# A change to a kernel

A Trainium2 kernel in Tile. Each change is traced through the code before it is run; then its result is given, and at the end why.

## The inputs

From the reference program:

~~~python
D_MODEL = 1024
BATCH = 1
SEQ = 256
DEPTH = 2
DEC_BATCH = 8
DEC_SEQ = 8
PAST_LEN = 2048
PAGE_SIZE = 128
GLA_HEADS = 4
GLA_DK = D_MODEL // 8
GLA_DV = D_MODEL // 4
GLA_GATE_RANK = 16
GLA_GATE_NORM = 16.0
GLA_CHUNK = 64
RWKV_HEAD = 64
RWKV_HEADS = D_MODEL // RWKV_HEAD
RWKV_WIDTH = RWKV_HEADS * RWKV_HEAD
RWKV_DECAY_LORA = 64
RWKV_A_LORA = 64
RWKV_G_LORA = 128
RWKV_GN_EPS = 64e-5
LRU_WIDTH = D_MODEL
LRU_BLOCKS = 8
LRU_BLOCK = LRU_WIDTH // LRU_BLOCKS
LRU_C = 8.0
CONV_W = 4
SSD_INNER = D_MODEL
SSD_HEADDIM = 64
SSD_HEADS = SSD_INNER // SSD_HEADDIM
SSD_GROUPS = 2
SSD_STATE = 128
SSD_CHUNK = 64
SSD_CONV_CH = SSD_INNER + 2 * SSD_GROUPS * SSD_STATE
D_FF = -(-8 * D_MODEL // (3 * 256)) * 256
NORM_EPS = 1e-6
GLA_COLS = 2 * GLA_HEADS * GLA_DK + 2 * GLA_HEADS * GLA_DV + GLA_GATE_RANK
RWKV_COLS = 3 * RWKV_WIDTH + RWKV_DECAY_LORA + RWKV_A_LORA + RWKV_G_LORA
IN0 = GLA_COLS + RWKV_COLS
MIX0 = GLA_HEADS * GLA_DV + RWKV_WIDTH
~~~

The reference program's inputs, by name, type and shape:

~~~text
x_prompt: float32 [1, 256, 1024]
x_sample: float32 [8, 8, 1024]
state_gla: float32 [8, 4, 128, 256]
state_rwkv: float32 [8, 16, 64, 64]
state_rwkv_shift: float32 [8, 3328]
state_lru: float32 [8, 1024]
state_lru_conv: float32 [8, 3, 1024]
state_ssd: float32 [8, 16, 64, 128]
state_ssd_conv: float32 [8, 3, 1536]
w_in0: float32 [1024, 6416]
gla_w_a2: float32 [16, 512]
gla_b_a: float32 [512]
gla_g_norm: float32 [256]
rwkv_mu: float32 [3328]
rwkv_w0: float32 [1024]
rwkv_w2: float32 [64, 1024]
rwkv_a0: float32 [1024]
rwkv_a2: float32 [64, 1024]
rwkv_g2: float32 [128, 1024]
rwkv_k_k: float32 [1024]
rwkv_k_a: float32 [1024]
rwkv_r_k: float32 [16, 64]
rwkv_ln_w: float32 [1024]
rwkv_ln_b: float32 [1024]
w_out0: float32 [2048, 1024]
w_in1: float32 [1024, 4624]
lru_conv_w: float32 [4, 1024]
lru_conv_b: float32 [1024]
lru_w_r: float32 [8, 128, 128]
lru_b_r: float32 [8, 128]
lru_w_i: float32 [8, 128, 128]
lru_b_i: float32 [8, 128]
lru_lambda: float32 [1024]
ssd_conv_w: float32 [4, 1536]
ssd_conv_b: float32 [1536]
ssd_dt_bias: float32 [16]
ssd_a_log: float32 [16]
ssd_d: float32 [16]
ssd_norm_w: float32 [1024]
w_out1: float32 [2048, 1024]
g_mix: float32 [2, 1024]
g_ffn: float32 [2, 1024]
w_ffn_gate: float32 [2, 1024, 2816]
w_ffn_up: float32 [2, 1024, 2816]
w_ffn_down: float32 [2, 2816, 1024]
g_final: float32 [1024]
~~~

## The kernel

This version passes the check below. Parts that the changes do not touch are left out, as marked.

~~~python
import math
from contextlib import ExitStack
import concourse.bass as bass
import concourse.tile as tile
from concourse import mybir
from concourse._compat import with_exitstack
from concourse.masks import make_identity
F32 = mybir.dt.float32
F32R = mybir.dt.float32r
I32 = mybir.dt.int32
AF = mybir.ActivationFunctionType
OP = mybir.AluOpType
AX = mybir.AxisListType
PSUM = bass.MemoryType.PSUM
P = 128
D = 1024
KD = 8
NP_ = 256
NS = 64
NT = 320
NB = 8
DFF = 2816
KF = DFF // P
R0 = 3088
GAMMA = math.exp(-0.5)
LNEXP = "natural_log_exp_and_others"
class Net:
    def __init__(self, ctx, tc, A, O):
        self.ctx, self.tc, self.nc, self.A, self.O = ctx, tc, tc.nc, A, O
        self.n = 0
        self.cst = ctx.enter_context(tc.tile_pool(name="cst", bufs=1))
        self.wp = ctx.enter_context(tc.tile_pool(name="wp", bufs=1))
        self.xp = ctx.enter_context(tc.tile_pool(name="xp", bufs=1))
        self.sp = ctx.enter_context(tc.tile_pool(name="sp", bufs=1))
        self.ps = ctx.enter_context(tc.tile_pool(name="ps", bufs=1, space=PSUM))
        self.dr = ctx.enter_context(tc.tile_pool(name="dr", bufs=1, space=bass.MemoryType.DRAM))
        self.NSP = 8
        self.dq = self.nc.sync
# ... lines 39 to 42 left out
    def t(self, pool, shape, tag, bufs=1, dt=F32):
        return pool.tile(list(shape), dt, name=self.nm(tag), tag=tag, bufs=bufs)
    def acc(self):
        return self.t(self.ps, [P, 512], "acc", self.NACC)
    def mx(self):
        return self.t(self.ps, [P, 512], "mx", self.NMX)
# ... lines 49 to 57 left out
    def act(self, out, in_, f, scale=1.0, bias=None):
        if bias is None:
            self.nc.scalar.activation(out, in_, f, scale=scale)
        else:
            self.nc.scalar.activation(out, in_, f, scale=scale, bias=bias)
    def tt(self, out, a, b, op, eng=None):
        (eng or self.nc.vector).tensor_tensor(out, a, b, op=op)
    def stt(self, out, a, s, b, op0, op1):
        self.nc.vector.scalar_tensor_tensor(out, a, s, b, op0=op0, op1=op1)
    def mm(self, out, l, r, start=True, stop=True):
        self.nc.tensor.matmul(out, l, r, start=start, stop=stop)
    def tr(self, out, in_):
        k = in_.shape[0]
        self.nc.tensor.transpose(out, in_, self.ident[:k, :k])
# ... lines 72 to 74 left out
    def consts(self):
        nc, c = self.nc, self.cst
        self.ident = self.t(c, [P, P], "ident")
        make_identity(nc, self.ident)
        self.one = self.t(c, [P, 1], "one")
        nc.gpsimd.memset(self.one, 1.0)
        self.ones = self.t(c, [P, P], "ones")
        nc.gpsimd.memset(self.ones, 1.0)
        self.eps = {}
        for v in (1e-6, 1e-5, 64e-5):
# ... lines 85 to 90 stand in the diff
        raw = self.t(pool, [rows, P], tag + "r")
        at, r = {}, 0
        for name, ap, n in specs:
            self.dq.dma_start(out=raw[r:r + n, :], in_=ap)
            at[name] = (r, n)
            r += n
        ps = self.mx()
        self.tr(ps[:, :rows], raw[:rows, :])
        col = self.t(pool, [P, rows], tag + "c")
        nc.vector.tensor_copy(col, ps[:, :rows])
        return {k: col[:, a:a + n] for k, (a, n) in at.items()}
    def split(self, src):
        s = self.t(self.sp, [P, 2, NT], "sp", self.NSP, F32R)
        self.act(s[:, 0, :], src, AF.Copy)
        self.tt(s[:, 1, :], src, s[:, 0, :].bitcast(F32), OP.subtract)
        return s
    def wload(self, w, r0, nk, c0, nc_):
        raw = self.t(self.wp, [P, 8, P], "wraw", 3)
        hi = self.t(self.wp, [P, 8, P], "whi", 2, F32R)
        lo = self.t(self.wp, [P, 8, P], "wlo", 2, F32R)
# ... lines 111 to 115 left out
    def lin(self, acc, w, r0, xs, c0, nc_=P, start=True, stop=True):
        n = len(xs)
        for k0 in range(0, n, 8):
            nk = min(8, n - k0)
            hi, lo = self.wload(w, r0 + k0 * P, nk, c0, nc_)
            for k in range(nk):
                x = xs[k0 + k]
                a = start and k0 + k == 0
                z = stop and k0 + k == n - 1
                o = acc[:nc_, :NT]
                self.mm(o, hi[:, k, :nc_], x[:, 0, :], a, False)
                self.mm(o, hi[:, k, :nc_], x[:, 1, :], False, False)
                self.mm(o, lo[:, k, :nc_], x[:, 0, :], False, z)
    def rstd(self, sq, n, eps, out):
        ps = self.mx()
        for i, s in enumerate(sq):
# ... lines 132 to 187 stand in the diff
                hid.append(z)
            for m in range(KD):
                ad = self.acc()
                self.lin(ad, wd, 0, hid, m * P)
# ... lines 192 to 203 left out
    def final(self, g):
        nc, O = self.nc, self.O
        with self.tc.tile_pool(name="fin", bufs=1) as p:
            ssum = self.t(p, [P, NT], "nsum", 1)
            for c in range(KD):
                if c == 0:
                    self.act(ssum, self.x[:, c, :], AF.Square)
                else:
                    sq = self.t(p, [P, NT], "nsq", 2)
# ... lines 213 to 234 left out
    def masks0(self, pool):
# ... lines 236 to 252 left out
        nc.gpsimd.memset(bo, 0.0)
        for b in (0, 64):
            nc.gpsimd.memset(bo[b:b + 64, b:b + 64], 1.0)
        self.bones = bo
        self.eye = self.t(pool, [P, 32, 8], "eye")
        e1 = self.t(self.sp, [P, 640], "sp", self.NSP)[:, :256].rearrange("p (s c) -> p s c", c=8)
        for d, e in enumerate((self.eye, e1)):
            nc.gpsimd.memset(e, 0.0)
            for r in range(0, P, 32):
                x = e[r:r + 32]
                self.sel(x, [[1, 32], [-1, 8]], -16 * (r // 64) - 8 * d, 0, 1.0, OP.not_equal)
                self.sel(x, [[0, 32], [0, 8]], -16 if d else 15, 1 if d else -1)
        self.tt(self.eye, self.eye, e1, OP.add, nc.gpsimd)
        self.rst = self.t(pool, [P, NT], "rst")
        nc.gpsimd.memset(self.rst, 1.0)
        nc.gpsimd.memset(self.rst[:, 0:NP_:64], 0.0)
# ... lines 269 to 285 stand in the diff
                sp.append((n, A['rwkv_' + n].rearrange("(n p) -> n p", p=P), 8))
# ... lines 287 to 293 stand in the diff
            self.omu = self.t(p, [P, 26], "omu")
            nc.vector.tensor_scalar(self.omu, p0['mu'], -1.0, 1.0, op0=OP.mult, op1=OP.add)
            self.hw0, self.ha0, self.hka, self.oka = (self.t(p, [P, 8], n) for n in ("hw0", "ha0", "hka", "oka"))
# ... lines 297 to 325 stand in the diff
            self.lora, self.sgl = lora, sg
            mix, gla = [], []
            parts = getattr(self, 'parts', 'rwkv gla out')
            G = self.gla_front(h, W)
            q = self.rwkv_front(0, h, W)
            for i in range(4):
# ... lines 332 to 334 left out
                gla += self.gla_head(i, G, h, W)
            self.shift_out()
            if hasattr(self, 'dbg'):
                for i, t in enumerate(gla):
                    nc.sync.dma_start(out=self.dbg[i * P:(i + 1) * P, :], in_=t)
                for i, t in enumerate(mix):
                    nc.sync.dma_start(out=self.dbg[1024 + i * P:1024 + (i + 1) * P, :], in_=t)
# ... lines 342 to 359 stand in the diff
    def vp(self):
        return self.t(self.m0, [P, 384], "vp", 2)
    def b2(self):
        return self.t(self.m0, [P, 512], "b2", 5)
    def rwkv_front(self, quarter, h, W):
        q = type("Quarter", (), {})()
        q.n = quarter
        t = lambda tag, w, n=1: self.t(self.m0, [P, 2, w], tag, n)
        q.AR = t("AR", 640).rearrange("p m (c a t) -> p m c a t", c=5, a=2)
        q.BKt = t("BKt", 640).rearrange("p m (c k) -> p m c k", c=5)
        q.SV = t("SV", 640).rearrange("p m (c k) -> p m c k", c=5)
        q.G = t("G", 640).rearrange("p m (c h t) -> p m c h t", c=5, h=2)
        q.GA = self.t(self.m0, [P, 64, 32], "GA", 1)
        q.GS = self.t(self.m0, [P, 2, 2, 64], "GS", 1)
        q.BV = t("BV", 320).rearrange("p m (c v) -> p m c v", c=5)
        q.bv = self.bv[:, 2 * quarter:2 * quarter + 2]
        q.wc = t("wc", 12)
        kr = [self.f1(), self.f1()]
# ... lines 378 to 386 stand in the diff
            self.mm(z[:, :NT], self.bones, sq)
            self.nc.vector.tensor_scalar(kn[:, i, :], z[:, :NT], 1e-24, None, op0=OP.max)
        self.act(kn, kn, AF.Ln)
        self.act(kn, kn, AF.Exp, -0.5)
        for i in range(2):
            self.rwkv_pair(q, quarter * 2 + i, i, h, W, kr[i], kn[:, i, :])
# ... lines 393 to 397 left out
        return self.rwkv_norm(q)
    def rwkv_pair(self, q, m, i, h, W, kr, kn):
        nc, p0 = self.nc, self.p0
        col = lambda n: p0[n][:, m:m + 1]
        c5 = lambda ap: ap.rearrange("p (c t) -> p c t", t=64)
        r = self.f1()
        vp = self.vp()
# ... lines 405 to 413 stand in the diff
        self.dq.dma_start(out=wa[64:128], in_=self.A['rwkv_a2'][:, cs])
        z = self.mx()
        self.mm(z[:, :NT], wa[0:64], self.lora[0:64])
        sg = self.f1()
        self.act(sg, z[:, :NT], AF.Tanh, 0.5, self.hw0[:, m:m + 1])
        nc.vector.tensor_scalar(sg, sg, 0.5, 0.5, op0=OP.mult, op1=OP.add)
        cu = self.f1()
        nc.vector.tensor_tensor_scan(cu, self.rst, sg, 0.0, op0=OP.mult, op1=OP.add)
        self.tt(sg, cu, sg, OP.subtract, nc.gpsimd)
        Wt = self.f1()
        self.act(Wt, cu, AF.Exp, -GAMMA)
        self.act(cu, cu, AF.Exp, GAMMA)
        self.act(sg, sg, AF.Exp, -GAMMA)
        IW, Wp = cu, sg
        nc.vector.tensor_copy(q.wc[:, i, 0:4], Wt[:, 63:NP_:64])
        nc.vector.tensor_copy(q.wc[:, i, 4:12], Wt[:, NP_ + 7:NT:8])
        z = self.mx()
        self.mm(z[:, :NT], wa[64:128], self.lora[64:128])
        a = self.f1()
        self.act(a, z[:, :NT], AF.Tanh, 0.5, self.ha0[:, m:m + 1])
        kk = self.f1()
        self.stt(kk, kr, col('k_k'), kn, OP.mult, OP.mult)
        f = self.f1()
        self.act(f, a, AF.Identity, self.hka[:, m:m + 1], self.oka[:, m:m + 1])
        self.tt(kr, kr, f, OP.mult)
        BK = self.t(self.m0, [P, 640], "BK", 2).rearrange("p (c a t) -> p c a t", c=5, a=2)
        self.tt(q.AR[:, i, :, 0, :], c5(kk), c5(Wp), OP.mult)
        self.tt(q.AR[:, i, :, 1, :], c5(r), c5(Wt), OP.mult)
        self.stt(kk, a, 1.0, kk, OP.add, OP.mult)
        self.stt(kk, kk, 0.5, IW, OP.mult, OP.mult)
        nc.gpsimd.tensor_copy(BK[:, :, 0, :], c5(kk))
        self.tt(BK[:, :, 1, :], c5(kr), c5(IW), OP.mult)
        self.stt(r, r, col('r_k'), kr, OP.mult, OP.mult)
        z = self.mx()
        self.mm(z[:, :NT], self.bones, r)
        self.tt(q.bv[:, i, :], z[:, :NT], v, OP.mult)
        for lo, n in ((0, 4), (4, 1)):
            z = self.mx()
            for c in range(lo, lo + n):
# ... lines 453 to 458 left out
        for lo, n in ((0, 4), (4, 1)):
# ... lines 460 to 494 left out
    def rwkv_inverse_s(self, q):
# ... lines 496 to 499 left out
        us, U, X, xr, T = (t[:64, 0:32], t[:32, 64:128], t[:32, 128:192], t[:, 192:208], t[:32, 256:320])
        nc.vector.tensor_reduce(us.rearrange("p (g t) -> p g t", t=8),
                                q.GS[0:64].rearrange("p m h (b t) -> p (m h) t b", t=8), axis=AX.X, op=OP.add)
        self.dq.dma_start(out=usd.rearrange("m h s t -> s (m h) t"), in_=us.rearrange("p (g t) -> p g t", t=8))
        self.dq.dma_start(out=U, in_=usd.rearrange("m h (b s) t -> (m h b) (s t)", s=8))
        v = lambda x: x.rearrange("p (s t) -> p s t", t=8)
        self.solve(v(U), v(X), T, 8)
        self.dq.dma_start(out=xsd.rearrange("m h (b s) t -> (m h b) (s t)", s=8), in_=X)
# ... lines 508 to 515 left out
    def rwkv_inverse(self, q):
        nc = self.nc
        U = self.t(self.m0, [P, 32, 32], "U", 1)
        X = self.t(self.m0, [P, 32, 8], "X", 1)
        T = self.t(self.m0, [P, 256], "T", 1)
# ... lines 521 to 532 left out
        XT = U.rearrange("p t s -> p (t s)")[:, :256].rearrange("p (t g) -> p t g", g=32)
        nc.vector.transpose(XT, X.rearrange("p s t -> p t s"))
        q.Tt = Tt = self.t(self.m0, [P, 2, 4, 64], "Tt", 1)
        for a in range(2):
            for b in range(2):
                src = XT[a * 64 + b * 32:a * 64 + b * 32 + 32].rearrange("p t (b g h) -> p h g b t", b=2, h=2)
# ... lines 539 to 582 left out
    def rwkv_prompt(self, q):
        nc = self.nc
        S = None
        for c in range(4):
# ... lines 587 to 606 left out
            if c:
                tmp = self.t(self.m0, [P, 2, 64], "rw", 2)
# ... lines 609 to 618 left out
        self.dq.dma_start(out=self.O[3][0, q.n * 4:q.n * 4 + 4].rearrange("h v k -> v h k"),
                            in_=o.rearrange("v (h k) -> v h k", k=64))
    def rwkv_sample(self, q):
        nc, A, O = self.nc, self.A, self.O
# ... lines 623 to 682 left out
    def rwkv_norm(self, q):
        nc, p0 = self.nc, self.p0
        yc, sq = (self.t(self.m0, [P, 2, NT], "fn", 2) for _ in range(2))
# ... lines 686 to 697 left out
        for i in range(2):
# ... lines 699 to 703 left out
            wg = self.t(self.m0, [P, P], "wg", 1)
# ... lines 705 to 726 left out
    def stack(self, src, first):
        t = self.g1_(F32R)
        v = t[:, :256].rearrange("p (b a t) -> p b a t", b=NB, a=4)
        hi, lo = (v[:, :, 0::2], v[:, :, 1::2]) if first else (v[:, :, 0:2], v[:, :, 2:4])
# ... lines 731 to 736 left out
    def g1_(self, dt=F32):
        return self.t(self.m0, [P, NT], "gg", self.NG1, dt)
    def gla_front(self, h, W):
        nc, A, O, p0 = self.nc, self.A, self.O, self.p0
        self.masks_gla(self.l0)
        hgn = self.t(self.l0, [P, 2], "hgn")
# ... lines 743 to 751 stand in the diff
            z = self.mx()
            ba = p0['b_a'][:, i:i + 1]
            self.mm(z[:, :NT], a2[:, i * P:(i + 1) * P], al)
# ... lines 755 to 762 left out
    def gla_head(self, i, G, h, W):
        nc, A, O = self.nc, self.A, self.O
        b, hgn = G
        b = b[:, i]
        E1, E2, E3 = self.g1_(), self.g1_(), self.g1_()
        self.act(E1, b, AF.Exp, 1.0 / 16)
        self.act(E2, b, AF.Exp, -1.0 / 16)
        for lo, hi, n, l in ((0, NP_, 4, 64), (NP_, NT, NB, 8)):
            x = b[:, lo:hi].rearrange("p (c t) -> p c t", t=l)
            self.tt(E3[:, lo:hi].rearrange("p (c t) -> p c t", t=l), x[:, :, l - 1:l].to_broadcast([P, n, l]), x,
# ... lines 773 to 785 stand in the diff
        self.mm(z[:64, NP_:NT], kd[:, NP_:NT], qd[:, NP_:NT])
        PT = self.PT[i % 2]
        nc.vector.copy_predicated(PT[:, :NP_], self.mkg[:, :NP_], z[:, :NP_])
# ... lines 789 to 798 stand in the diff
        kt = self.t(self.m0, [P, 256], "gkt", 1).rearrange("p (g k) -> p g k", g=2)
        z = self.mx()
        y = self.mx()
        for j in range(2):
            for g in range(2):
                self.tr(z[:, g * 256 + j * P:g * 256 + j * P + P], v[j][:, g * P:(g + 1) * P])
            self.tr(y[:64, j * P:(j + 1) * P], v[j][:, NP_:NT])
# ... lines 806 to 834 left out
        self.dq.dma_start(out=O[2][0, i], in_=S[4])
# ... lines 836 to 846 left out
        for b4 in range(4):
            S0 = self.t(self.m0, [P, 2, 256], "S0", 3)
            self.dq.dma_start(out=S0, in_=sd[b4, i])
            for g in range(2):
                c0 = NP_ + (g * 4 + b4) * 8
# ... lines 852 to 864 left out
        sq = [self.g1_(), self.g1_()]
        for j in range(2):
            self.act(sq[j], o[j], AF.Square)
        self.tt(sq[0], sq[0], sq[1], OP.add, nc.gpsimd)
        r = sq[1]
        self.rstd([sq[0]], 256, 1e-5, r)
        res = []
# ... lines 872 to 882 stand in the diff
    def softplus(self, pool, out, u):
        nc = self.nc
        r, n = u.shape
# ... lines 886 to 925 left out
    def g1(self, dt=F32):
        return self.t(self.m1, [P, NT], "g1", self.NG1, dt)
    NG1, NS4 = 14, 13
    def s4(self):
        return self.t(self.m1, [P, 1024], "s4", self.NS4)
    def conv(self, acc, ch, n, w, b, pad, out):
        nc = self.nc
# ... lines 933 to 977 stand in the diff
            self.masks1(p)
            self.hbr, self.hbi, self.hnw = (self.t(p, [P, 8], n) for n in ("hbr", "hbi", "hnw"))
            for dst, n in ((self.hbr, 'br'), (self.hbi, 'bi'), (self.hnw, 'nw')):
                nc.vector.tensor_scalar(dst, p1[n], 0.5, None, op0=OP.mult)
            nl, pl = self.t(p, [P, 8], "nl"), self.t(p, [P, 8], "pl")
            with tc.tile_pool(name="spl", bufs=1) as q:
                nc.vector.tensor_scalar(nl, p1['lam'], -1.0, None, op0=OP.mult)
# ... lines 985 to 988 left out
            v16 = self.t(p, [16, 2], "v16")
            for i, n in enumerate(('ssd_dt_bias', 'ssd_a_log')):
                self.dq.dma_start(out=v16[:, i:i + 1], in_=A[n].rearrange("(h a) -> h a", a=1))
            self.act(v16[:, 1:2], v16[:, 1:2], AF.Exp)
            nc.vector.tensor_scalar(v16[:, 1:2], v16[:, 1:2], -1.0, None, op0=OP.mult)
            self.v16 = v16
            self.dcol = self.t(p, [P, 8], "dcol")
            for hh in range(2):
                self.dq.dma_start(out=self.dcol[hh * 64:hh * 64 + 64],
                                    in_=A['ssd_d'].rearrange("(m a) -> a m", a=2)[hh].partition_broadcast(64))
# ... lines 999 to 1015 stand in the diff
                s = self.ssd_front(h, W)
            if 'lru' in parts:
                lru = [self.lru_front(n, h, W) for n in range(8)]
                self.lru_out()
            if 'ssd' in parts:
                ssd = self.ssd_back(s, h, W)
# ... lines 1022 to 1024 left out
            if hasattr(self, 'dbg'):
                for i, t in enumerate(lru):
                    nc.sync.dma_start(out=self.dbg[i * P:(i + 1) * P, :], in_=t)
                for i, t in enumerate(ssd):
                    nc.sync.dma_start(out=self.dbg[1024 + i * P:1024 + (i + 1) * P, :], in_=t)
            if 'out' in parts:
                self.out_proj(A['w_out1'], [(0, c) for c in lru] + [(1024, c) for c in ssd])
# ... lines 1032 to 1039 stand in the diff
        for nm_, b in (('lru_w_r', self.hbr), ('lru_w_i', self.hbi)):
            w = self.t(self.m1, [P, P], "lrw", 2)
            self.dq.dma_start(out=w, in_=A[nm_][n])
            z = self.mx()
            self.mm(z[:, :NT], w, xc)
            t = self.g1()
# ... lines 1046 to 1048 left out
        av, e = self.g1(), self.g1()
        self.act(av, r, AF.Exp, col(self.nl), col(self.nl))
        self.act(r, r, AF.Tanh, col(self.pl), col(self.pl))
        self.act(e, av, AF.Square)
        self.stt(e, e, 1.0, r, OP.add, OP.mult)
        self.act(e, e, AF.Sqrt)
# ... lines 1055 to 1061 stand in the diff
        nc.vector.tensor_tensor_scan(hs, av, i, 0.0, op0=OP.mult, op1=OP.add)
# ... lines 1063 to 1071 stand in the diff
        self.act(s, s, AF.Tanh, 0.044715 * math.sqrt(2.0 / math.pi))
# ... lines 1073 to 1086 stand in the diff
        pl = self.m1
# ... lines 1088 to 1096 stand in the diff
        nc.vector.tensor_tensor_scan(cs, self.rs16, u, 0.0, op0=OP.mult, op1=OP.add)
        nc.vector.tensor_copy(R[32:48], cs)
        cl = u
        for lo, hi, n, l in ((0, NP_, 4, 64), (NP_, NT, NB, 8)):
            x = cs[:, lo:hi].rearrange("p (c t) -> p c t", t=l)
            self.tt(cl[:, lo:hi].rearrange("p (c t) -> p c t", t=l), x[:, :, l - 1:l].to_broadcast([16, n, l]), x,
# ... lines 1103 to 1110 left out
        self.dq.dma_start(out=csd.rearrange("c h t -> h c t"), in_=cs.rearrange("h (c t) -> h c t", t=64))
        self.dq.dma_start(out=ecd, in_=ec)
        self.dq.dma_start(out=dwd, in_=dw)
# ... lines 1114 to 1119 left out
        self.dq.dma_start(out=q.Ls.rearrange("p h t -> p (h t)"),
                            in_=csd[4].rearrange("h t -> (h t)").partition_broadcast(64))
# ... lines 1122 to 1127 left out
        ps = self.mx()
# ... lines 1129 to 1133 left out
        ps = self.mx()
# ... lines 1135 to 1138 left out
        for x, tk, r in ((q.L[0], TK[:, 0, 32:48], P), (q.L[1], TK[:, 1, 32:48], P), (q.Ls, TK[:64, 2, 32:48], 64)):
            self.tt(x, x, tk.unsqueeze(2).to_broadcast([r, 16, 64]), OP.subtract)
# ... lines 1141 to 1148 stand in the diff
            self.act(t, y, AF.Tanh, 0.5)
            o = self.t(pool, [P, NT], tag, bufs)
            self.stt(t, t, 1.0, y, OP.add, OP.mult)
            self.act(o, t, AF.Copy, 0.5)
# ... lines 1153 to 1222 left out
        for hf in range(2):
# ... lines 1224 to 1228 left out
        self.dq.dma_start(out=O[7][0].rearrange("(m a) e s -> (a e) m s", a=2), in_=o)
        return q
    def stack1(self, s, first):
        t = self.g1(F32R)
        v = t[:, :256].rearrange("p (b a t) -> p b a t", b=NB, a=4)
        hi, lo = (v[:, :, 0::2], v[:, :, 1::2]) if first else (v[:, :, 0:2], v[:, :, 2:4])
# ... lines 1235 to 1240 left out
    def ssd_back(self, q, h, W):
        out = []
        for gr in range(2):
            ys, ss = [], None
            for m in range(gr * 4, gr * 4 + 4):
                y = self.ssd_pair(q, m, h, W)
                ys.append(y)
                sq = self.g1()
# ... lines 1249 to 1259 left out
    def ssd_pair(self, q, m, h, W):
        nc, A, O = self.nc, self.A, self.O
        gr = m // 4
        N = self.s4().rearrange("p (b s) -> p b s", b=NB)
        self.dq.dma_start(out=N, in_=A['state_ssd'][:, 2 * m:2 * m + 2].rearrange("b a e s -> (a e) b s"))
        T = self.s4().rearrange("p (b s) -> p b s", b=NB)
        for hf in range(2):
# ... lines 1267 to 1270 left out
        I = self.mx()
# ... lines 1272 to 1274 left out
        for b in range(NB):
            c0 = NP_ + b * 8
# ... lines 1277 to 1300 left out
        st = self.g1(F32R)
        self.act(st[:, :256], z[:, :256], AF.Copy)
        for g in range(2):
            z = self.mx()
            self.mm(z, st[:, g * P:(g + 1) * P], q.Bx[gr][:, g].rearrange("p b s -> p (b s)"))
            for b4 in range(4):
                b = g * 4 + b4
# ... lines 1308 to 1328 stand in the diff
    n.ffn(1, g['f1'])
    n.final(g['fin'])
_INS = ['x_prompt', 'x_sample', 'state_gla', 'state_rwkv', 'state_rwkv_shift', 'state_lru', 'state_lru_conv',
        'state_ssd', 'state_ssd_conv', 'w_in0', 'gla_w_a2', 'gla_b_a', 'gla_g_norm', 'rwkv_mu', 'rwkv_w0',
        'rwkv_w2', 'rwkv_a0', 'rwkv_a2', 'rwkv_g2', 'rwkv_k_k', 'rwkv_k_a', 'rwkv_r_k', 'rwkv_ln_w', 'rwkv_ln_b',
        'w_out0', 'w_in1', 'lru_conv_w', 'lru_conv_b', 'lru_w_r', 'lru_b_r', 'lru_w_i', 'lru_b_i', 'lru_lambda',
# ... lines 1335 to 1339 left out
def kernel(**inputs):
# ... lines 1341 to 1344 left out
    arrays, A, O = {}, {}, []
    for name in _INS:
        a = _np.ascontiguousarray(inputs[name])
        arrays[f"in_{name}_dram"] = a
        A[name] = nc.dram_tensor(f"in_{name}_dram", a.shape, mybir.dt.from_np(a.dtype), kind="ExternalInput").ap()
    for i, shape in enumerate(_OUTS):
        O.append(nc.dram_tensor(f"out_{i}_dram", shape, F32, kind="ExternalOutput").ap())
# ... lines 1352 to 1355 left out
~~~

## The check

Each version is built for the chip and then run in the instruction-level simulator with its race detector on. The run must end, and the outputs must be finite and agree with the reference within bounds. A version can fail by a data race, a semaphore race, a deadlock, NaN or inf, wrong values, a read of memory that it has not written, or a refusal by the build. The simulator fills memory that was never written with NaN and refuses most reads of bytes that still belong to an earlier tile. Tile gives a tile its slot at its first write; tiles of one tag take their slots in the order in which the code first writes them, while other ready work may be reordered; a deadlock over slots is found when the kernel is built.

## Change 1, to the kernel above

~~~diff
--- before.py
+++ after.py
@@ -85,6 +85,27 @@
             e = self.t(c, [P, 1], f"eps{len(self.eps)}")
             nc.gpsimd.memset(e, v)
             self.eps[v] = e
+    def rows_in(self, out, rows):
+        ps = self.mx()
+        n = rows.shape[0]
+        for r0 in range(0, n, P):
+            k = min(P, n - r0)
+            s = self.t(self.cst, [P, P], "rows", 3)
+            self.dq.dma_start(out=s[:k], in_=rows[r0:r0 + k])
+            self.tr(ps[:, r0:r0 + k], s[:k])
+        self.nc.vector.tensor_copy(out, ps[:, :n])
+    def rows_out(self, cols, *dst):
+        n = cols.shape[1]
+        for r0 in range(0, n, P):
+            k = min(P, n - r0)
+            ps = self.mx()
+            self.tr(ps[:k, :P], cols[:, r0:r0 + k])
+            s = self.t(self.cst, [P, P], "rows", 3)
+            self.nc.vector.tensor_copy(s[:k], ps[:k, :P])
+            for c0, rows in dst:
+                lo, hi = max(r0, c0), min(r0 + k, c0 + rows.shape[0])
+                if lo < hi:
+                    self.dq.dma_start(out=rows[lo - c0:hi - c0], in_=s[lo - r0:hi - r0])
     def params(self, pool, tag, specs):
         nc = self.nc
         rows = sum(s[2] for s in specs)
@@ -132,56 +153,75 @@
             self.mm(ps[:, :NT], self.ones, s, i == 0, i == len(sq) - 1)
         self.act(out, ps[:, :NT], AF.Ln, 1.0 / n, self.eps[eps])
         self.act(out, out, AF.Exp, -0.5)
-    def norm(self, pool, x, g):
+    def norm(self, tmp, x, g, room, first):
         nc = self.nc
-        ssum = self.t(pool, [P, NT], "nsum", 1)
+        h = type("Normed", (), {})()
+        h.raw, h.first, h.tmp = [], first, tmp
+        ssum = tmp()
         for c in range(KD):
+            s = room()
+            self.act(s[:, 0, :], x[:, c, :], AF.Copy, g[:, c:c + 1])
+            self.stt(s[:, 1, :], x[:, c, :], g[:, c:c + 1], s[:, 0, :].bitcast(F32), OP.mult, OP.subtract)
+            h.raw.append(s)
             if c == 0:
                 self.act(ssum, x[:, c, :], AF.Square)
             else:
-                sq = self.t(pool, [P, NT], "nsq", 2)
+                sq = tmp()
                 self.act(sq, x[:, c, :], AF.Square)
                 if c < KD - 1:
                     self.tt(ssum, ssum, sq, OP.add, nc.gpsimd)
-        r = self.t(pool, [P, NT], "nr", 1)
-        self.rstd([ssum, sq], D, 1e-6, r)
-        out = []
+        h.r = tmp()
+        self.rstd([ssum, sq], D, 1e-6, h.r)
+        h.x = []
         for c in range(KD):
-            h = self.t(pool, [P, NT], "nh", 2)
-            self.stt(h, x[:, c, :], g[:, c:c + 1], r, OP.mult, OP.mult)
-            out.append(self.split(h))
-        return out
+            t = tmp()
+            self.stt(t, x[:, c, :], g[:, c:c + 1], h.r, OP.mult, OP.mult)
+            h.x.append(self.split(t))
+        return h
+    def proj(self, h, w, c0, n=P):
+        a = self.acc()
+        if h.first == 0:
+            self.lin(a, w, 0, h.x, c0, n)
+            return a[:n, :NT]
+        h.first -= 1
+        self.lin(a, w, 0, h.raw, c0, n)
+        t = h.tmp()[:n]
+        self.tt(t, a[:n, :NT], h.r[:n], OP.mult)
+        return t
     def new_x(self):
         return self.t(self.xp, [P, KD, NT], "x")
-    def load_x(self):
+    def load_x(self, pool):
         nc, A = self.nc, self.A
         self.x = self.new_x()
-        with self.tc.tile_pool(name="xin", bufs=1) as p:
-            raws = []
+        raws = []
+        for hf in range(2):
             for g, (src, n) in enumerate(((A['x_prompt'][0, 0:128, :], 128), (A['x_prompt'][0, 128:256, :], 128),
                                           (A['x_sample'].rearrange("b t d -> (b t) d"), 64))):
-                r = self.t(p, [P, D], f"xin{g}")
-                nc.sync.dma_start(out=r[:n, :], in_=src)
+                r = self.t(pool, [P, 512], f"xin{g}", 2)
+                nc.sync.dma_start(out=r[:n, :], in_=src[:, hf * 512:hf * 512 + 512])
                 raws.append((r, n))
-            for c in range(KD):
-                ps = self.acc()
-                for g, (r, n) in enumerate(raws):
-                    self.tr(ps[:, g * P:g * P + n], r[:n, c * P:(c + 1) * P])
-                nc.vector.tensor_copy(self.x[:, c, :], ps[:, :NT])
+        return raws
+    def turn_x(self, raws):
+        for c in range(KD):
+            ps = self.acc()
+            for g in range(3):
+                r, n = raws[c // 4 * 3 + g]
+                self.tr(ps[:, g * P:g * P + n], r[:n, c % 4 * P:(c % 4 + 1) * P])
+            self.nc.vector.tensor_copy(self.x[:, c, :], ps[:, :NT])
     def ffn(self, layer, g):
         nc, A = self.nc, self.A
         wg, wu, wd = (A[n][layer] for n in ('w_ffn_gate', 'w_ffn_up', 'w_ffn_down'))
         with self.tc.tile_pool(name=f"ffn{layer}", bufs=1) as p:
-            h = self.norm(p, self.x, g)
+            h = self.norm(lambda: self.t(p, [P, NT], "ft", 8), self.x, g,
+                          lambda: self.t(p, [P, 2, NT], "fr", 8, F32R), 4)
             hid = []
             for m in range(KF):
-                ag, au = self.acc(), self.acc()
-                self.lin(ag, wg, 0, h, m * P)
-                self.lin(au, wu, 0, h, m * P)
+                ag = self.proj(h, wg, m * P)
+                au = self.proj(h, wu, m * P)
                 s = self.t(p, [P, NT], "fs", 2)
-                self.act(s, ag[:, :NT], AF.Silu)
+                self.act(s, ag, AF.Silu)
                 y = self.t(p, [P, NT], "fy", 2)
-                self.tt(y, s, au[:, :NT], OP.mult)
+                self.tt(y, s, au, OP.mult)
                 z = self.t(p, [P, 2, NT], "fz", KF, F32R)
                 self.act(z[:, 0, :], y, AF.Copy)
                 self.tt(z[:, 1, :], y, z[:, 0, :].bitcast(F32), OP.subtract)
@@ -269,17 +309,23 @@
         nc.gpsimd.memset(self.rst[:, NP_::8], 0.0)
     def mix_shift(self, acc, ch, dst):
         mu = self.p0['mu'][:, ch:ch + 1]
-        self.act(dst, acc[:, :NT], AF.Copy, self.omu[:, ch:ch + 1])
+        self.act(dst, acc, AF.Copy, self.omu[:, ch:ch + 1])
         self.stt(dst[:, 1:NP_], acc[:, 0:NP_ - 1], mu, dst[:, 1:NP_], OP.mult, OP.add)
         d3 = dst[:, NP_:NT].rearrange("p (b t) -> p b t", t=8)
         a3 = acc[:, NP_:NT].rearrange("p (b t) -> p b t", t=8)
         self.stt(d3[:, :, 1:], a3[:, :, :7], mu, d3[:, :, 1:], OP.mult, OP.add)
-        self.stt(d3[:, :, 0], self.shT[:, ch, :], mu, d3[:, :, 0], OP.mult, OP.add)
+        self.stt(d3[:, :, 0], self.shT[:, :, ch], mu, d3[:, :, 0], OP.mult, OP.add)
         self.nc.vector.tensor_copy(self.shg[:, :, ch], acc[:, 255:NT:8])
     def layer0(self):
         nc, A, O, tc = self.nc, self.A, self.O, self.tc
         with ExitStack() as cx:
             self.l0 = p = cx.enter_context(tc.tile_pool(name="l0", bufs=1))
+            self.m0 = cx.enter_context(tc.tile_pool(name="m0", bufs=1))
+            room = []
+            for n in ("AR", "BKt", "SV", "G"):
+                t = self.t(self.m0, [P, 4, NT], n, 1, F32R)
+                room += [t[:, 0:2], t[:, 2:4]]
+            h = self.norm(self.f1, self.x, self.g['m0'], lambda: room.pop(0), 2)
             f = lambda n, k: (n, A[n].rearrange("(n p) -> n p", p=P), k)
             sp = [('mu', A['rwkv_mu'].rearrange("(n p) -> n p", p=P), 26)]
             for n in ('w0', 'a0', 'k_k', 'k_a', 'ln_w', 'ln_b'):
@@ -287,7 +333,6 @@
             sp.append(('r_k', A['rwkv_r_k'].rearrange("(n a) k -> n (a k)", a=2), 8))
             sp.append(('b_a', A['gla_b_a'].rearrange("(n p) -> n p", p=P), 4))
             sp.append(('g_n', A['gla_g_norm'].rearrange("(n p) -> n p", p=P), 2))
-            sp.append(('g', A['g_mix'][0].rearrange("(n p) -> n p", p=P), 8))
             self.p0 = self.params(p, "p0", sp)
             self.masks0(p)
             p0 = self.p0
@@ -297,29 +342,18 @@
             for dst, n in ((self.hw0, 'w0'), (self.ha0, 'a0'), (self.hka, 'k_a')):
                 nc.vector.tensor_scalar(dst, p0[n], 0.5, None, op0=OP.mult)
             nc.vector.tensor_scalar(self.oka, p0['k_a'], -0.5, 1.0, op0=OP.mult, op1=OP.add)
-            self.shT = self.t(p, [P, 26, 8], "shT")
+            self.shT = self.t(p, [P, 8, 26], "shT")
+            self.rows_in(self.shT.rearrange("p b c -> p (b c)"), A['state_rwkv_shift'].rearrange("b (c p) -> (b c) p", p=P))
             self.shg = self.t(p, [P, 9, 26], "shg")
-            with tc.tile_pool(name="shl", bufs=1) as q:
-                s = self.t(q, [8, 26 * P], "shl")
-                self.dq.dma_start(out=s, in_=A['state_rwkv_shift'])
-                ps = self.mx()
-                for ch in range(26):
-                    self.tr(ps[:, ch * 8:ch * 8 + 8], s[:, ch * P:(ch + 1) * P])
-                nc.vector.tensor_copy(self.shT.rearrange("p a b -> p (a b)"), ps[:, :208])
-            with tc.tile_pool(name="n0", bufs=1) as q:
-                h = self.norm(q, self.x, p0['g'])
             xd = self.t(self.dr, [P, KD, NT], "xd")
             nc.sync.dma_start(out=xd, in_=self.x)
             self.bv = self.new_x()
             W = A['w_in0']
             C0 = R0 + 3072
-            self.m0 = cx.enter_context(tc.tile_pool(name="m0", bufs=1))
             lora = self.t(p, [P, NT], "lora")
             sg = self.t(p, [P, NT], "sgl")
             for i, dst in enumerate((lora, sg)):
-                a = self.acc()
-                self.lin(a, W, 0, h, C0 + i * P)
-                self.mix_shift(a, 24 + i, dst)
+                self.mix_shift(self.proj(h, W, C0 + i * P), 24 + i, dst)
             self.act(lora[0:64], lora[0:64], AF.Tanh)
             self.act(sg, sg, AF.Tanh, 0.5)
             nc.vector.tensor_scalar(sg, sg, 0.5, 0.5, op0=OP.mult, op1=OP.add)
@@ -342,18 +376,8 @@
             if 'out' in parts:
                 self.out_proj(A['w_out0'], [(1024, c) for c in mix] + [(0, c) for c in gla], xd)
     def shift_out(self):
-        nc, O = self.nc, self.O
-        s = self.shg.rearrange("p j c -> p (j c)")
-        ps = self.mx()
-        st = self.vp()[:104].rearrange("p (a b) -> p a b", a=3)
-        for i, (lo, n) in enumerate(((26, 104), (130, 104), (0, 26))):
-            self.tr(ps[:n, i * P:(i + 1) * P], s[:, lo:lo + n])
-        nc.vector.tensor_copy(st[:, 0:2, :], ps[:104, 0:256].rearrange("p (a b) -> p a b", a=2))
-        nc.vector.tensor_copy(st[:26, 2, :], ps[:26, 256:384])
-        dst = O[11].rearrange("b (c p) -> (b c) p", p=P)
-        self.dq.dma_start(out=dst[0:104], in_=st[:, 0, :])
-        self.dq.dma_start(out=dst[104:208], in_=st[:, 1, :])
-        self.dq.dma_start(out=O[4].rearrange("b (c p) -> (b c) p", p=P), in_=st[:26, 2, :])
+        v = lambda o: o.rearrange("b (c p) -> (b c) p", p=P)
+        self.rows_out(self.shg.rearrange("p j c -> p (j c)"), (0, v(self.O[4])), (26, v(self.O[11])))
     NF1, NG1 = 11, 11
     def f1(self):
         return self.t(self.m0, [P, NT], "f1", self.NF1)
@@ -378,9 +402,7 @@
         kn = t("kn", 320)
         for i in range(2):
             m = quarter * 2 + i
-            a = self.acc()
-            self.lin(a, W, 0, h, R0 + (8 + m) * P)
-            self.mix_shift(a, 8 + m, kr[i])
+            self.mix_shift(self.proj(h, W, R0 + (8 + m) * P), 8 + m, kr[i])
             sq = self.f1()
             self.act(sq, kr[i], AF.Square, self.p0['k_k'][:, m:m + 1])
             z = self.mx()
@@ -405,9 +427,7 @@
         nc.gpsimd.memset(vp[:, 0:64], 0.0)
         v = vp[:, 64:384]
         for dst, ch in ((r, m), (v, 16 + m)):
-            a = self.acc()
-            self.lin(a, W, 0, h, R0 + ch * P)
-            self.mix_shift(a, ch, dst)
+            self.mix_shift(self.proj(h, W, R0 + ch * P), ch, dst)
         cs = slice(m * P, (m + 1) * P)
         wa = self.t(self.m0, [P, P], "wl", 2)
         self.dq.dma_start(out=wa[0:64], in_=self.A['rwkv_w2'][:, cs])
@@ -743,9 +763,7 @@
         nc.vector.tensor_scalar(hgn, p0['g_n'], 0.5, None, op0=OP.mult)
         a2, al = self.t(self.l0, [16, 512], "ga2"), self.t(self.l0, [16, NT], "gal")
         self.dq.dma_start(out=a2, in_=A['gla_w_a2'])
-        a = self.acc()
-        self.lin(a, W, 0, h, 2048, 16)
-        self.act(al, a[:16, :NT], AF.Copy)
+        self.act(al, self.proj(h, W, 2048, 16), AF.Copy)
         b = self.t(self.m0, [P, 4, NT], "gb")
         M = [self.g1_() for _ in range(4)]
         for i in range(4):
@@ -773,13 +791,11 @@
                     OP.subtract, nc.gpsimd)
         self.act(E3, E3, AF.Exp, 1.0 / 16)
         qd, kd, kc = self.g1_(), self.g1_(), self.g1_()
-        a = self.acc()
-        self.lin(a, W, 0, h, i * P)
-        self.stt(qd, a[:, :NT], P ** -0.5, E1, OP.mult, OP.mult)
-        a = self.acc()
-        self.lin(a, W, 0, h, 512 + i * P)
-        self.tt(kd, a[:, :NT], E2, OP.mult)
-        self.tt(kc, a[:, :NT], E3, OP.mult)
+        a = self.proj(h, W, i * P)
+        self.stt(qd, a, P ** -0.5, E1, OP.mult, OP.mult)
+        a = self.proj(h, W, 512 + i * P)
+        self.tt(kd, a, E2, OP.mult)
+        self.tt(kc, a, E3, OP.mult)
         z = self.mx()
         for g in range(2):
             self.mm(z[:, g * P:(g + 1) * P], kd[:, g * P:(g + 1) * P], qd[:, g * P:(g + 1) * P])
@@ -789,10 +805,8 @@
         nc.vector.copy_predicated(PT[:64, NP_:NT], self.mkg[:64, NP_:NT], z[:64, NP_:NT])
         v = []
         for j in range(2):
-            a = self.acc()
-            self.lin(a, W, 0, h, 1024 + i * 256 + j * P)
             t = self.g1_()
-            self.act(t, a[:, :NT], AF.Copy)
+            self.act(t, self.proj(h, W, 1024 + i * 256 + j * P), AF.Copy)
             v.append(t)
         vt = self.t(self.m0, [P, 512], "gvt", 1).rearrange("p (g v) -> p g v", g=2)
         vs = self.g1_()[:, :256]
@@ -872,11 +886,10 @@
         for j in range(2):
             t = o[j]
             self.stt(t, t, hgn[:, j:j + 1], r, OP.mult, OP.mult)
-            a = self.acc()
-            self.lin(a, W, 0, h, 2064 + i * 256 + j * P)
+            a = self.proj(h, W, 2064 + i * 256 + j * P)
             th = self.g1_()
-            self.act(th, a[:, :NT], AF.Tanh, 0.5)
-            self.stt(th, th, 1.0, a[:, :NT], OP.add, OP.mult)
+            self.act(th, a, AF.Tanh, 0.5)
+            self.stt(th, th, 1.0, a, OP.add, OP.mult)
             self.tt(t, t, th, OP.mult)
             res.append(t)
         return res
@@ -933,45 +946,37 @@
         tap = lambda j: w[:, j * n + ch:j * n + ch + 1]
         self.act(pad[:, ch, 0:8, 3:11], acc[:, NP_:NT].rearrange("p (b t) -> p b t", t=8), AF.Copy)
         nc.vector.tensor_copy(pad[:, ch, 8, 8:11], acc[:, NP_ - 3:NP_])
-        self.act(out, acc[:, :NT], AF.Identity, tap(3), b[:, ch:ch + 1])
+        self.act(out, acc, AF.Identity, tap(3), b[:, ch:ch + 1])
         o3 = out[:, NP_:NT].rearrange("p (b t) -> p b t", t=8)
         for j in range(1, 4):
             self.stt(out[:, j:NP_], acc[:, 0:NP_ - j], tap(3 - j), out[:, j:NP_], OP.mult, OP.add)
             self.stt(o3, pad[:, ch, 0:8, 3 - j:11 - j], tap(3 - j), o3, OP.mult, OP.add)
     def pad_in(self, state, n, tag):
-        nc = self.nc
         pad = self.t(self.l1, [P, n, 9, 11], tag)
-        with self.tc.tile_pool(name=tag + "l", bufs=1) as q:
-            s = self.t(q, [24, n * P], tag + "l")
-            self.dq.dma_start(out=s, in_=state.rearrange("b j c -> (b j) c"))
-            ps = self.mx()
-            for ch in range(n):
-                self.tr(ps[:, ch * 24:ch * 24 + 24], s[:, ch * P:(ch + 1) * P])
-            nc.vector.tensor_copy(pad[:, :, 0:8, 0:3], ps[:, :n * 24].rearrange("p (c b j) -> p c b j", c=n, j=3))
+        st = self.t(self.l1, [P, 24 * n], tag + "s")
+        self.rows_in(st, state.rearrange("b j (c p) -> (b j c) p", p=P))
+        self.nc.gpsimd.tensor_copy(pad[:, :, 0:8, 0:3], st.rearrange("p (b j c) -> p c b j", j=3, c=n))
         return pad
     def pad_out(self, pad, n, prompt, sample, tag):
-        nc = self.nc
-        for c0 in range(0, n, 4):
-            o = self.t(self.l1, [27, 512], "pdq", 2)
-            ps = self.mx()
-            t = self.t(self.l1, [P, 4, 27], "pdo", 2)
-            nc.vector.tensor_copy(t.rearrange("p c (b j) -> p c b j", j=3), pad[:, c0:c0 + 4, :, 8:11])
-            for c in range(4):
-                self.tr(ps[:27, c * P:(c + 1) * P], t[:, c, :])
-            self.act(o, ps[:27, :], AF.Copy)
-            cs = slice(c0 * P, (c0 + 4) * P)
-            self.dq.dma_start(out=sample.rearrange("b j c -> (b j) c")[:, cs], in_=o[:24, :])
-            self.dq.dma_start(out=prompt.rearrange("b j c -> (b j) c")[:, cs], in_=o[24:27, :])
+        st = self.t(self.l1, [P, 27 * n], tag)
+        v = st.rearrange("p (b j c) -> p b j c", j=3, c=n)
+        self.nc.gpsimd.tensor_copy(v, pad[:, :, :, 8:11].rearrange("p c b j -> p b j c"))
+        r = lambda o: o.rearrange("b j (c p) -> (b j c) p", p=P)
+        self.rows_out(st, (0, r(sample)), (24 * n, r(prompt)))
     def layer1(self):
         nc, A, O, tc = self.nc, self.A, self.O, self.tc
         with ExitStack() as cx:
             self.l1 = p = cx.enter_context(tc.tile_pool(name="l1", bufs=1))
+            self.m1 = cx.enter_context(tc.tile_pool(name="m1", bufs=1))
+            room = []
+            for _ in range(8):
+                room.append(self.t(self.m1, [P, 1024], "s4", self.NS4, F32R)[:, :640].rearrange("p (a t) -> p a t", a=2))
+            h = self.norm(self.g1, self.x, self.g['m1'], lambda: room.pop(0), 2)
             rows = lambda n: A[n].rearrange("(n p) -> n p", p=P)
             flat = lambda n: A[n].rearrange("a (n p) -> (a n) p", p=P)
             p1 = self.params(p, "p1", [('lw', flat('lru_conv_w'), 32), ('lb', rows('lru_conv_b'), 8),
                                        ('br', A['lru_b_r'], 8), ('bi', A['lru_b_i'], 8),
-                                       ('lam', rows('lru_lambda'), 8),
-                                       ('g', A['g_mix'][1].rearrange("(n p) -> n p", p=P), 8)])
+                                       ('lam', rows('lru_lambda'), 8)])
             p1.update(self.params(p, "p2", [('sw', flat('ssd_conv_w'), 48), ('sb', rows('ssd_conv_b'), 12),
                                             ('nw', rows('ssd_norm_w'), 8)]))
             self.p1 = p1
@@ -999,17 +1004,8 @@
             self.lpad = self.pad_in(A['state_lru_conv'], 8, "lpad")
             self.spad = self.pad_in(A['state_ssd_conv'], 12, "spad")
             self.lsT, self.lsg = self.t(p, [P, 8, 8], "lsT"), self.t(p, [P, 9, 8], "lsg")
-            with tc.tile_pool(name="lsl", bufs=1) as q:
-                s = self.t(q, [8, D], "lsl")
-                self.dq.dma_start(out=s, in_=A['state_lru'])
-                ps = self.mx()
-                for n in range(8):
-                    self.tr(ps[:, n * 8:n * 8 + 8], s[:, n * P:(n + 1) * P])
-                nc.vector.tensor_copy(self.lsT.rearrange("p a b -> p (a b)"), ps[:, :64])
-            with tc.tile_pool(name="n1", bufs=1) as q:
-                h = self.norm(q, self.x, p1['g'])
+            self.rows_in(self.lsT.rearrange("p b n -> p (b n)"), A['state_lru'].rearrange("b (n p) -> (b n) p", p=P))
             W = A['w_in1']
-            self.m1 = cx.enter_context(tc.tile_pool(name="m1", bufs=1))
             parts = getattr(self, 'parts', 'ssd lru out')
             ssd, lru = [], []
             if 'ssd' in parts:
@@ -1032,8 +1028,7 @@
     def lru_front(self, n, h, W):
         nc, A, p1 = self.nc, self.A, self.p1
         col = lambda t: t[:, n:n + 1]
-        a = self.acc()
-        self.lin(a, W, 0, h, 1024 + n * P)
+        a = self.proj(h, W, 1024 + n * P)
         xc = self.g1()
         self.conv(a, n, 8, p1['lw'], p1['lb'], self.lpad, xc)
         th = []
@@ -1055,7 +1050,7 @@
         self.stt(i, i, 1.0, xc, OP.add, OP.mult)
         self.stt(i, i, 0.5, e, OP.mult, OP.mult)
         t8 = self.t(self.m1, [P, 8], "t8", 2)
-        self.tt(t8, av[:, NP_::8], self.lsT[:, n, :], OP.mult)
+        self.tt(t8, av[:, NP_::8], self.lsT[:, :, n], OP.mult)
         self.tt(i[:, NP_::8], i[:, NP_::8], t8, OP.add)
         nc.vector.memset(av[:, NP_::8], 0.0)
         hs = self.t(self.l1, [P, NT], "mo", 8)
@@ -1063,9 +1058,8 @@
         nc.vector.tensor_copy(self.lsg[:, :, n], hs[:, 255:NT:8])
         return hs
     def lru_gate(self, n, hs, h, W):
-        a = self.acc()
-        self.lin(a, W, 0, h, n * P)
-        x = a[:, :NT]
+        a = self.proj(h, W, n * P)
+        x = a
         s = self.g1()
         self.act(s, x, AF.Square)
         self.stt(s, s, 1.0 / 0.044715, x, OP.add, OP.mult)
@@ -1073,14 +1067,10 @@
         self.stt(s, s, 1.0, x, OP.add, OP.mult)
         self.stt(hs, s, 0.5, hs, OP.mult, OP.mult)
     def lru_out(self):
-        nc, O = self.nc, self.O
+        O = self.O
         self.pad_out(self.lpad, 8, O[6], O[13], "lpo")
-        ps = self.mx()
-        self.tr(ps[:72, :P], self.lsg.rearrange("p j n -> p (j n)"))
-        o = self.t(self.l1, [72, P], "lso")
-        self.act(o, ps[:72, :P], AF.Copy)
-        self.dq.dma_start(out=O[5].rearrange("b (n p) -> (b n) p", p=P), in_=o[0:8])
-        self.dq.dma_start(out=O[12].rearrange("b (n p) -> (b n) p", p=P), in_=o[8:72])
+        v = lambda o: o.rearrange("b (n p) -> (b n) p", p=P)
+        self.rows_out(self.lsg.rearrange("p j n -> p (j n)"), (0, v(O[5])), (8, v(O[12])))
     def ssd_front(self, h, W):
         nc, A, O, p1 = self.nc, self.A, self.O, self.p1
         q = type("Ssd", (), {})()
@@ -1088,9 +1078,8 @@
         R = self.t(pl, [96, NT], "R3")
         nc.gpsimd.memset(R, 0.0)
         u = self.g1()[:16]
-        a = self.acc()
-        self.lin(a, W, 0, h, 4608, 16)
-        self.act(u, a[:16, :NT], AF.Identity, 1.0, self.v16[:, 0:1])
+        a = self.proj(h, W, 4608, 16)
+        self.act(u, a, AF.Identity, 1.0, self.v16[:, 0:1])
         self.softplus(lambda r, n: self.g1()[:r, :n], R[0:16], u)
         nc.vector.tensor_scalar(u, R[0:16], self.v16[:, 1:2], None, op0=OP.mult)
         cs = self.g1()[:16]
@@ -1141,8 +1130,7 @@
             nc.vector.tensor_scalar(x, x, 0.0, None, op0=OP.min)
             self.act(x, x, AF.Exp)
         def silu(ch, pool, tag, bufs):
-            a = self.acc()
-            self.lin(a, W, 0, h, 3072 + ch * P)
+            a = self.proj(h, W, 3072 + ch * P)
             y = self.g1()
             self.conv(a, ch, 12, p1['sw'], p1['sb'], self.spad, y)
             t = self.g1()
@@ -1308,21 +1296,24 @@
                 e = NP_ + 8 * b + 7
                 self.stt(N[:, b, :], N[:, b, :], q.CE[:, m, e:e + 1], z[:, b4 * P:(b4 + 1) * P], OP.mult, OP.add)
         self.dq.dma_start(out=O[14][:, 2 * m:2 * m + 2].rearrange("b a e s -> (a e) b s"), in_=N)
-        a = self.acc()
-        self.lin(a, W, 0, h, 2048 + m * P)
+        a = self.proj(h, W, 2048 + m * P)
         th = self.g1()
-        self.act(th, a[:, :NT], AF.Tanh, 0.5)
-        self.stt(th, th, 1.0, a[:, :NT], OP.add, OP.mult)
+        self.act(th, a, AF.Tanh, 0.5)
+        self.stt(th, th, 1.0, a, OP.add, OP.mult)
         self.tt(y, y, th, OP.mult)
         return y
 @with_exitstack
 def body(ctx, tc, A, O):
     n = Net(ctx, tc, A, O)
-    n.consts()
-    g = n.params(n.cst, "pg", [('f0', A['g_ffn'][0].rearrange("(n p) -> n p", p=P), 8),
-                               ('f1', A['g_ffn'][1].rearrange("(n p) -> n p", p=P), 8),
-                               ('fin', A['g_final'].rearrange("(n p) -> n p", p=P), 8)])
-    n.load_x()
+    vec = lambda t: t.rearrange("(n p) -> n p", p=P)
+    with tc.tile_pool(name="xin", bufs=1) as p:
+        raws = n.load_x(p)
+        n.consts()
+        g = n.params(n.cst, "pg", [('m0', vec(A['g_mix'][0]), 8), ('m1', vec(A['g_mix'][1]), 8),
+                                   ('f0', vec(A['g_ffn'][0]), 8), ('f1', vec(A['g_ffn'][1]), 8),
+                                   ('fin', vec(A['g_final']), 8)])
+        n.g = g
+        n.turn_x(raws)
     n.layer0()
     n.ffn(0, g['f0'])
     n.layer1()
~~~

### Trace

**Step 1. The hunks, in diff order.**
- `rows_in`, `rows_out`: new helpers. They use the `mx` PSUM tag and a `cst` tag `rows` (3 slots, 512 B per partition each).
- `norm`: now takes `tmp`, `room` and `first`. It builds `h.raw` (8 F32R tiles of gain times x), `h.r`, and `h.x` (8 splits, tag `sp`).
- `proj`: multiplies by `h.raw` and scales by `h.r` for the first calls, then uses `h.x`.
- `load_x`, `turn_x`: x is loaded in six half tiles, tags `xin0..2`, 2 slots each. The transposes come later.
- `ffn`: tags `ft` (8) and `fr` (8), `first` 4.
- `mix_shift`: reads a view; `shT` becomes `[P, 8, 26]`.
- `layer0`: opens `m0` early, takes `room` from tags AR, BKt, SV and G, and moves `norm` ahead of `params` and `masks0`. Pools `shl` and `n0` are removed.
- `shift_out`: uses `rows_out`.
- `rwkv_front`, `rwkv_pair`, `gla_front`, `gla_head`: `acc` plus `lin` becomes `proj`.
- `conv`, `pad_in`, `pad_out`: row helpers and GpSimd copies.
- `layer1`: opens `m1` early, takes `room` from tag `s4`, and moves `norm` ahead of the parameters and `masks1`. `lsT` becomes `[P, 8(b), 8(n)]`.
- lru, ssd: `proj`, `lsT[:, :, n]`, `rows_out`.
- `body`: the x DMAs are issued before `consts`; gains m0 and m1 join `pg`.

**Step 2. Row helpers.** For the shift state n = 8·26 = 208: trip r0 = 0 has k = 128 and trip r0 = 128 has k = 80. The columns read, `ps[:, :208]`, are exactly those written. For `pad_in`, n = 192 and 288, the latter in trips of 128, 128 and 32; all are below 512 fp32, one bank. `rows_out` on 9·26 = 234 columns has trips of 128 and 106. Destination (26, 208 rows) takes s rows 26..127 into rows 0..101, then s rows 0..105 into 102..207. Destination (0, 26 rows) is served by trip 0 alone. `shg` index 0 is column 255, the prompt, so the mapping agrees with O[4] and O[11]. The counts close.

**Step 3. Layouts.** `rows_in` yields columns in (b c) order, which `shT [P, 8, 26]` and `shT[:, :, ch]` match. `lsT` is (b n), read as `[:, :, n]`. The pads go (b j c) to (c b j) through a rearranged view of SBUF on GpSimd, with no PSUM operand. `pad_out` sends samples (b = 0..7, columns 0..24n−1) and the prompt (from 24n), matching `pad[:, ch, 8, 8:11]`.

**Step 4. Algebra of `proj`.** r depends only on the token column, and `ones` broadcasts it over all partitions. So W·(g·x)·r equals W·(g·x·r), and `h.r[:n]` is right for n = 16. `h.raw` splits g·x into a rounded high part and a remainder, as `split` does. The tensor_tensor in `proj` has one PSUM input. In `qd`, `kd` and `conv` the PSUM view is likewise the only PSUM operand. No fault here.

**Step 5. Slots for `h.raw` in layer 0.** Each of AR, BKt, SV and G holds `[P, 4, NT]`, 1280 elements, the same bytes as the later `[P, 2, 640]`. The two first `proj` calls are lora and sg, after which `h.first` is 0. Then `gla_front` and `rwkv_front` use `h.x`, and the next AR tile waits only for the raw readers. Could that wait be circular? The raw readers are the first two projections, which do not need AR again. Their own inputs are the weights, raw and r, so this closes.

**Step 6. `f1` in `norm`.** There are 11 slots. `ssum` and the last `sq` die at `rstd`. `h.r` lives until the second projection. Each t dies after its split. Rotation proceeds without trouble.

**Step 7. Tag `sp`: who holds it now?** `self.NSP = 8`. `split` takes `self.t(self.sp, [P, 2, NT], "sp", self.NSP, F32R)`. The new `norm` runs `h.x.append(self.split(t))` for c = 0..7, so slots 0 to 7 are all filled by `h.x[0..7]`. Only after that does `layer0` call `self.masks0(p)`, which has
`e1 = self.t(self.sp, [P, 640], "sp", self.NSP)[:, :256]`.
This is the ninth tile of the tag. Its first write is `nc.gpsimd.memset(e, 0.0)` on the second trip of the loop over `(self.eye, e1)`. Earlier, `masks0` stood before `norm`: e1 took a slot, died at the add into `self.eye`, and the eighth split could reuse it. That order is now reversed.

**Step 8. When does a slot of `h.x` become free?** A slot frees after its last reader. `lin(a, w, 0, h.x, c0, n)` reads all eight in every projection after the first two: `gla_front`, each RWKV quarter, and each GLA head up to `2064 + i * 256 + j * P` with i = 3. So e1's memset must follow the last layer 0 projection. Tiles of one tag are first written in code order, so e1 cannot take a slot ahead of the splits.

**Step 9. Do those projections need e1?** `self.tt(self.eye, self.eye, e1, OP.add, nc.gpsimd)` finishes `eye`. Its reader is not printed. `eye` is `[P, 32, 8]`, the shape of X in `rwkv_inverse`, whose start lies in the omitted lines 521 to 532, so a read in the inverse is an inference from shape and purpose. With it, quarter 0 gives X, then XT and `q.Tt`, and then the rest of the quarter. Could all later projections run without quarter 0 finishing? AR, BKt, SV, G, U and X have one slot each. Quarter 1 writes AR only when quarter 0's readers are done, and its `f1` tiles (11 slots) stay occupied while its pairs cannot write AR. Quarters 2 and 3 need still more `f1` and `vp` (2 slots) to drain their `acc` banks. So the projections of quarter 3 cannot all issue.

The cycle is: e1 memset → last projection over `h.x[0]` → slots of later quarters → quarter 0's inverse → `eye` → e1. Reordering of ready work does not help, since every link is data or a slot.

**Step 10. Can anything break it?** `NSP` is set to 8 in `__init__`. The omitted lines 39 to 42 are too few to restructure the pool, though a changed value there is not visible. The `layer0` lines between `norm` and `masks0` are printed and free nothing of tag `sp`. The `h.raw` tiles live in `m0`, so they give no relief.

**Step 11. Remaining places.** In layer 1, raw uses 8 of 13 `s4` slots and is released after two projections. Whether `masks1` borrows an `sp` or `s4` slot is not printed. `body` loads x in 3·2·2 KiB = 12 KiB per partition, in a pool that closes after `turn_x`. `ident` is written in `consts` before the first transpose. The full SBUF total cannot be formed.

**Step 12. Weighing.** The row helpers, layouts and algebra hold. The one fault is the ninth `sp` tile in `masks0`, asked for while all eight slots are held by `h.x`, which is read to the end of the layer. It does not depend on timing and should be found when slots are scheduled at build. The forecast is a deadlock; the doubt is the unprinted reader of `eye` and the unformed space total.

Verdict before the run: it deadlocks (chance of passing: 5 in 100).

### Result

The version deadlocked.

~~~text
DeadlockException: Deadlock detected!
Tile sp_63_284 (needed by I-302, InstMemset from kernel.py::300) is waiting for a slot of tag 'sp' of pool 'sp' (bufs=8); all of that tag's slots are held by sp_40_210, sp_42_215, sp_44_220, sp_46_225, sp_48_230, sp_50_235, sp_52_240, sp_54_245.
Tile wg_267_1368 (needed by I-1369, InstDMACopy from kernel.py::725) is waiting for a slot of tag 'wg' of pool 'm0' (bufs=1); all of that tag's slots are held by wg_265_1361.
Tile S0_407_2060 (needed by I-2061, InstDMACopy from kernel.py::863) is waiting for a slot of tag 'S0' of pool 'm0' (bufs=3); all of that tag's slots are held by S0_401_2024, S0_403_2036, S0_405_2048.
Tile x_1038_5417 (needed by I-5418, InstDMACopy from kernel.py::238) is waiting for a slot of tag 'x' of pool 'xp' (bufs=1); all of that tag's slots are held by x_76_346.
Tile vp_521_2686 (needed by I-2687, InstMemset from kernel.py::427) is waiting for a slot of tag 'vp' of pool 'm0' (bufs=2); all of that tag's slots are held by vp_292_1468, vp_322_1634.
Tile wl_560_2926 (needed by I-2927, InstDMACopy from kernel.py::433) is waiting for a slot of tag 'wl' of pool 'm0' (bufs=2); all of that tag's slots are held by wl_331_1708, wl_530_2760.
Tile wc_275_1379 (needed by I-1557, InstTensorCopy from kernel.py::448) is waiting for a slot of tag 'wc' of pool 'm0' (bufs=1); all of that tag's slots are held by wc_117_517.
Tile AR_268_1372 (needed by I-1570, InstTensorTensor from kernel.py::64) is waiting for a slot of tag 'AR' of pool 'm0' (bufs=1); all of that tag's slots are held by AR_110_510.
Tile acc_514_2642 (needed by I-2649, InstMatmult from kernel.py::68) is waiting for a slot of tag 'acc' of pool 'ps' (bufs=3); all of that tag's slots are held by acc_412_2084, acc_417_2120, acc_508_2601.
Tile whi_528_2726 (needed by I-2729, InstActivation from kernel.py::60) is waiting for a slot of tag 'whi' of pool 'wp' (bufs=2); all of that tag's slots are held by whi_516_2644, whi_524_2690.
[cut]
~~~

## Trying a fix

Steps 7 to 9 found it: sp_63_284, awaited by I-302, is e1; sp_40_210 to sp_54_245 are h.x. The scratch needs a slot that frees soon: an f1 slot fits 256 columns. masks1 also moved behind its norm; its body is unprinted, so its earlier order is restored.

~~~diff
--- before.py
+++ after.py
@@ -296,5 +296,5 @@
         self.bones = bo
         self.eye = self.t(pool, [P, 32, 8], "eye")
-        e1 = self.t(self.sp, [P, 640], "sp", self.NSP)[:, :256].rearrange("p (s c) -> p s c", c=8)
+        e1 = self.f1()[:, :256].rearrange("p (s c) -> p s c", c=8)
         for d, e in enumerate((self.eye, e1)):
             nc.gpsimd.memset(e, 0.0)
@@ -968,4 +968,5 @@
         with ExitStack() as cx:
             self.l1 = p = cx.enter_context(tc.tile_pool(name="l1", bufs=1))
+            self.masks1(p)
             self.m1 = cx.enter_context(tc.tile_pool(name="m1", bufs=1))
             room = []
@@ -981,5 +982,4 @@
                                             ('nw', rows('ssd_norm_w'), 8)]))
             self.p1 = p1
-            self.masks1(p)
             self.hbr, self.hbi, self.hnw = (self.t(p, [P, 8], n) for n in ("hbr", "hbi", "hnw"))
             for dst, n in ((self.hbr, 'br'), (self.hbi, 'bi'), (self.hnw, 'nw')):
~~~

m0 is open before masks0, and an f1 slot has 320 columns for the 256 of e1. Its slots, but for the one that h.r holds until the second projection, drain as the splits and rstd finish, and e1 dies at the add into eye, so no cycle through h.x remains. No tag grows. The risks are a masks1 that reads p1, the unformed space total with m0 and m1 open early, and a later slot fault that the first one hid. Chance of passing: 81 in 100.

The patched version passed the check.

The pass confirms that an `f1` slot for `e1` ends the wait on tag `sp`; it does not test the `masks1` move alone, and the patched version was not run on a chip. The patch cures the fault for the check. The move rests on a guess at left-out lines, as the try says, and gives up the place of `masks1` behind the layer 1 `norm`. It restores the earlier order against `norm` but not against the `params` calls: `masks1` stood after `self.p1 = p1` before the change, and the patch puts it ahead of both `params` calls.

## Why change 1 failed

A tile needs a free slot of its tag at its first write, and tiles of one tag are first written in code order; the first half comes from the message, the second from the stated slot order.

Before the change `masks0` ran before `norm`. `e1` was then written ahead of the eight splits and was dead after the add into `self.eye`, so the eighth split could take its slot.

On a chip. The build stops while the instructions are being ordered, so no program exists and nothing reaches a chip.

The trace in hindsight. Steps 7 and 8 decided it, and both hold: they count the slots of tag `sp` at the first write of `e1` and follow the holders to their last reader.

Step 1 lists `conv` under row helpers and GpSimd copies, which fits only `pad_in` and `pad_out`: the one line changed in `conv` reads `acc` in place of `acc[:, :NT]`. This has no bearing on the forecast.

Step 9 rests partly on a left-out line, the read of `eye` in the inverse, and says so. Its claim that quarter 1 cannot write AR is borne out by `AR_268_1372` waiting on `AR_110_510`. The doubt in step 10 about the value of `NSP` is settled: the message shows bufs=8 for `sp`. The space total that step 11 left open did not stop the patched version. What `masks1` borrows stays unsettled, since the patched version moved it ahead of `norm`.

To carry over. When a setup block that borrows a slot of a shared tag is moved behind a block that fills that tag with long-lived tiles, count the slots at the borrower's first write. Then follow whether the holders' last readers depend, through data or through other slots, on what the borrower produces.
